# A change to a kernel

A Trainium2 kernel in Tile. Each change is traced through the code before it is run; then its result is given, and at the end why.

## The inputs

From the reference program:

~~~python
D_MODEL = 1024
BATCH = 1
SEQ = 1024
DEPTH = 1
MLA_HEADS = 8
MLA_Q_RANK = 384
MLA_KV_RANK = 256
MLA_NOPE = 64
MLA_ROPE = 32
MLA_V = 64
MLA_WIDTH = MLA_HEADS * MLA_V
ROPE_THETA = 10000.0
Q_BLOCK = 128
GLA_HEADS = 4
GLA_HEAD_K = 64
GLA_HEAD_V = 128
GLA_DK = GLA_HEADS * GLA_HEAD_K
GLA_DV = GLA_HEADS * GLA_HEAD_V
GLA_GATE_RANK = 16
GLA_GATE_NORMALIZER = 16.0
GLA_CHUNK = 64
PLE_DIM = 256
EPS = 1e-6
IN_SPLITS = (
    MLA_Q_RANK,
    MLA_KV_RANK,
    MLA_ROPE,
    MLA_WIDTH,
    GLA_DK,
    GLA_DK,
    GLA_DV,
    GLA_GATE_RANK,
    GLA_DV,
    D_MODEL,
    D_MODEL,
)
IN_WIDTH = sum(IN_SPLITS)
kernel_name = 'hybrid_mla_gla_gated_merge_ple'
_drawn_inputs = setup_inputs
def setup_inputs(seed: int = 0) -> dict:
    key = jax.random.key(seed)
    ks = jax.random.split(key, 24)
    f32 = jnp.float32
    def w(k, shape, fan_in):
        return jax.random.normal(k, shape, f32) * (fan_in ** -0.5)
    def gain(k, shape):
        return 1.0 + 0.02 * jax.random.normal(k, shape, f32)
    x = jax.random.normal(ks[0], (BATCH, SEQ, D_MODEL), f32)
    p = jax.random.normal(ks[1], (DEPTH, BATCH, SEQ, PLE_DIM), f32)
    offs = jax.random.randint(ks[2], (BATCH, 1), 0, 4096, dtype=jnp.int32)
    positions = offs + jnp.arange(SEQ, dtype=jnp.int32)[None, :]
    return {
        'x': x,
        'p': p,
        'positions': positions,
        'norm_in_g': gain(ks[3], (DEPTH, D_MODEL)),
        'w_in': w(ks[4], (DEPTH, D_MODEL, IN_WIDTH), D_MODEL),
        'q_norm_g': gain(ks[5], (DEPTH, MLA_Q_RANK)),
        'w_uq': w(ks[6], (DEPTH, MLA_Q_RANK, MLA_HEADS * (MLA_NOPE + MLA_ROPE)), MLA_Q_RANK),
        'kv_norm_g': gain(ks[7], (DEPTH, MLA_KV_RANK)),
        'w_ukv': w(ks[8], (DEPTH, MLA_KV_RANK, MLA_HEADS * (MLA_NOPE + MLA_V)), MLA_KV_RANK),
        'w_gk_up': w(ks[9], (DEPTH, GLA_GATE_RANK, GLA_DK), GLA_GATE_RANK),
        'b_gk': 0.1 * jax.random.normal(ks[10], (DEPTH, GLA_DK), f32),
        'gla_norm_g': gain(ks[11], (DEPTH, GLA_HEAD_V)),
        'w_mla_br': w(ks[12], (DEPTH, MLA_WIDTH, D_MODEL), MLA_WIDTH),
        'w_gla_br': w(ks[13], (DEPTH, GLA_DV, D_MODEL), GLA_DV),
        'w_out': w(ks[14], (DEPTH, D_MODEL, D_MODEL), D_MODEL),
        'w_ple': w(ks[15], (DEPTH, PLE_DIM, D_MODEL), PLE_DIM),
        'ple_norm_g': gain(ks[16], (DEPTH, D_MODEL)),
        'ple_gate_norm_g': gain(ks[17], (DEPTH, D_MODEL)),
        'w_ple_gate': w(ks[18], (DEPTH, D_MODEL, D_MODEL), D_MODEL),
        'final_norm_g': gain(ks[19], (D_MODEL,)),
    }
def setup_inputs(seed=0):
    import zlib
    import numpy as np
    out = dict(_drawn_inputs(seed))
    spreads = {}
    factors = {'norm_in_g': 4.885,
     'q_norm_g': 8.0,
     'kv_norm_g': 8.0,
     'b_gk': 4.464,
     'gla_norm_g': 29.001,
     'ple_norm_g': 50.168,
     'ple_gate_norm_g': 64.0,
     'final_norm_g': 8.024}
    for name, (base, spread) in spreads.items():
        noise = np.random.default_rng([zlib.crc32(name.encode()), seed]).standard_normal(out[name].shape)
        drawn = base * np.exp(spread * noise) if base else spread * noise
        out[name] = __import__('jax').numpy.asarray(drawn.astype(out[name].dtype))
    for name, factor in factors.items():
        out[name] = (out[name] * factor).astype(out[name].dtype)
    return out
~~~

## The kernel

This version passes the check below. Parts that the changes do not touch are left out, as marked.

~~~python
import math
import numpy as np
import concourse.bass as bass
import concourse.tile as tile
from concourse import mybir
F32 = mybir.dt.float32
F32R = mybir.dt.float32r
I32 = mybir.dt.int32
AF = mybir.ActivationFunctionType
ALU = mybir.AluOpType
PSUM = bass.MemoryType.PSUM
DRAM = bass.MemoryType.DRAM
P = 128
S = 1024
D = 1024
HALF = 512
# ... lines 17 to 24 stand in the diff
NVEC = 40
C_ID, C_GM, C_CM, C_RST, C_FREQ, C_SGN = 0, 128, 256, 1280, 1792, 1793
NCST = 1795
MAGIC = 12582912.0
TWO_PI = 2.0 * math.pi
def _pieces(v):
    a = np.float64(v)
    out = []
    for _ in range(2):
        m, e = math.frexp(a)
        p = math.ldexp(round(math.ldexp(m, 12)), e - 12)
        out.append(p)
        a = a - p
    out.append(float(np.float32(a)))
    return out
def hybrid_kernel(tc, a, out):
    nc = tc.nc
    from contextlib import ExitStack
    with ExitStack() as ctx:
        sp = ctx.enter_context(tc.tile_pool(name="slots", bufs=1))
        cp = ctx.enter_context(tc.tile_pool(name="cst", bufs=1))
        tp = ctx.enter_context(tc.tile_pool(name="tmp", bufs=NTMP))
        sm = ctx.enter_context(tc.tile_pool(name="small", bufs=4))
        dr = ctx.enter_context(tc.tile_pool(name="scratch", bufs=1, space=DRAM))
# ... lines 49 to 55 left out
        def alloc(dt=F32, name="t"):
            i = free.pop(0)
            t = pools[i >= NSLOT].tile([P, S], dt, tag=f"s{i}", name=uid(name))
            held[id(t)] = (i, t)
            return t
        def drop(*ts):
            for t in ts:
                if id(t) in held:
                    i, _ = held.pop(id(t))
                    free.append(i)
        def big(dt, name):
            return sp.tile([P, 8 * S], dt, tag="big", name=name)
        def t2(name, dt=F32):
            return tp.tile([P, HALF], dt, tag="t2", name=uid(name))
        def small(name, w, dt=F32, bufs=4):
            return sm.tile([P, w], dt, tag=f"{name}{w}", name=uid(name), bufs=bufs)
        def f(t):
            return t.bitcast(F32)
        def hs(h):
            return slice(h * HALF, (h + 1) * HALF)
        ident = cp.tile([P, P], F32, name="ident")
        ones = cp.tile([P, P], F32, name="ones")
        wm0 = cp.tile([P, NVEC + 128], F32, name="wm0")
# ... lines 79 to 86 left out
        def col(c):
            return vec[:, c : c + 1]
        def psum_pool(tags, ps):
            def get(tag, name="ps"):
                w, bufs = tags[tag]
                return ps.tile([P, w], F32, tag=tag, name=uid(name), bufs=bufs)
            return get
        def split(dst_hi, dst_lo, src, eng=None):
            nc.scalar.activation(dst_hi, src, AF.Copy)
            (eng or nc.vector).tensor_tensor(dst_lo, src, f(dst_hi), op=ALU.subtract)
        def split_gain(dst_hi, dst_lo, src, g):
            nc.scalar.activation(dst_hi, src, AF.Copy, scale=g)
            nc.vector.scalar_tensor_tensor(dst_lo, src, g, f(dst_hi), op0=ALU.mult, op1=ALU.subtract)
        def load_w(src, w, eng=None):
            raw = alloc(F32, "wr")
            nc.sync.dma_start(raw[:, :w], src)
            hi = alloc(F32R, "wh")
            lo = hi[:, HALF:S] if w <= HALF else alloc(F32R, "wl")
# ... lines 105 to 107 left out
        def mm3(ps, lh, ll, rh, rl, first, last, more=False):
            nc.tensor.matmul(ps, lh, rh, start=first, stop=False, skip_group_check=more)
            nc.tensor.matmul(ps, lh, rl, start=False, stop=False, skip_group_check=more)
            nc.tensor.matmul(ps, ll, rh, start=False, stop=last, skip_group_check=more)
        def halves(xh, xl):
            return lambda kt, h: (xh[kt][:, hs(h)], xl[kt][:, hs(h)])
        def pair(t):
            return t[:, 0:HALF], t[:, HALF:S]
        def bank(get, hi, lo, w, c0, kts, x, h, evict, tag="d"):
            ps = get(tag, "d")
            n = len(kts)
            for i, kt in enumerate(kts):
                c = slice(c0 + kt * w, c0 + kt * w + w)
                mm3(ps[:w], hi[:, c], lo[:, c], *x(kt, h), i == 0, i == n - 1)
            evict(h, ps)
        def stream(get, jobs, x, primed=None, ahead=1, order=None):
            order = order or [(n, h) for n in range(len(jobs)) for h in range(2)]
            ws, todo = {}, list(dict.fromkeys(n for n, _ in order))
            if primed:
                ws[todo.pop(0)] = primed
            def fetch():
                if todo:
                    n = todo.pop(0)
                    ws[n] = load_w(jobs[n][0], jobs[n][1] * jobs[n][2])
            while len(ws) < ahead:
                fetch()
            yield
            left = dict.fromkeys(range(len(jobs)), 2)
            for n, h in order:
                src, w, nk, evict = jobs[n]
                if left[n] == 2:
                    fetch()
                bank(get, *ws[n], w, 0, range(nk), x, h, evict)
                left[n] -= 1
# ... lines 142 to 158 stand in the diff
                    sums[n] = alloc(F32, "ws")
                s1, s2 = sums[n][:, :W], sums[n][:, W:]
                ws[n, j] = alloc(F32R, "sw")
                if j == 0:
                    nc.gpsimd.tensor_tensor(s1, a21, a22, op=ALU.add)
                    nc.gpsimd.tensor_tensor(s2, s1, a11, op=ALU.subtract)
                    nc.gpsimd.tensor_tensor(a21, a11, a21, op=ALU.subtract)
# ... lines 166 to 187 stand in the diff
                elif j == 1:
                    st["v"] = t2("v")
                    nc.vector.tensor_tensor(st["v"], st["b"], st["e"], op=ALU.add)
                elif j == 3:
                    w_, z = t2("w"), t2("z22")
                    st["u"] = w_
# ... lines 194 to 220 stand in the diff
            nc.vector.tensor_scalar(v, ss, 1.0 / n, EPS, op0=ALU.mult, op1=ALU.add)
            yi = small("ny", w, I32)
            nc.vector.tensor_scalar(yi, v.bitcast(I32), 1, None, op0=ALU.logical_shift_right)
            nc.vector.tensor_scalar(yi, yi, -1, 1597463007, op0=ALU.mult, op1=ALU.add)
            y = yi.bitcast(F32)
            for it in range(3):
# ... lines 227 to 230 left out
                nc.vector.scalar_tensor_tensor(o, t, 1.5, y, op0=ALU.add, op1=ALU.mult)
                y = o
        def newton1(dst, s1, s2, n):
            v = small("mv", 1)
            nc.vector.tensor_scalar(v, s1, s2, 0.5 / n, op0=ALU.add, op1=ALU.mult)
            yi = small("my", 1, I32)
            nc.vector.tensor_scalar(yi, v.bitcast(I32), 1, None, op0=ALU.logical_shift_right)
            nc.vector.tensor_scalar(yi, yi, -1, 1593268703 - 2**31, op0=ALU.mult, op1=ALU.add)
# ... lines 239 to 245 left out
        def rstd_rows(get, tag, acc, n, r):
            pr = get(tag, "ss")
# ... lines 248 to 250 left out
        def rstd_parts(r):
            rh, rl = small("rh", 8, F32R, bufs=2), small("rl", 8, bufs=2)
            nc.scalar.activation(rh, r, AF.Copy)
            nc.vector.tensor_tensor(rl, r, f(rh), op=ALU.subtract)
            return f(rh), rl
        def rstd_bcast(get, tag, parts, h):
            pb = get(tag, "rb")[:, :HALF]
            for i, r in enumerate(parts):
                dg = t2("dg", F32R)
                nc.vector.tensor_tensor(
                    dg.rearrange("p (t c) -> p t c", c=P),
                    ident.unsqueeze(1).to_broadcast([P, 4, P]),
# ... lines 263 to 267 left out
        d_e = [dr.tile([P, S], F32, name=f"d_e{m}") for m in range(8)]
        d_gm = [dr.tile([P, S], F32, name=f"d_gm{m}") for m in range(4)]
        d_ta = [dr.tile([P, S], F32, name=f"d_ta{m}") for m in range(8)]
# ... lines 271 to 276 stand in the diff
        def job(i, evict):
            return (a["w_in"][i * P : (i + 1) * P, :], P, 8, evict)
        rb = alloc(F32, "rb")
        kr = alloc(F32, "kr")
        gqkv = big(F32, "gqkv")
        gq = [gqkv[:, t * S : (t + 1) * S] for t in range(2)]
        gk = [gqkv[:, (2 + t) * S : (3 + t) * S] for t in range(2)]
# ... lines 284 to 290 stand in the diff
                def ev(h, ps):
                    nc.vector.scalar_tensor_tensor(gq[t][:, hs(h)], ps, 0.125, rb[:, hs(h)], op0=ALU.mult, op1=ALU.mult)
                return ev
            def ev_k(t):
# ... lines 295 to 302 stand in the diff
            nc.sync.dma_start(wm0, a["w_misc"][:, 0 : NVEC + 128])
            xq, xT = [[], []], []
# ... lines 305 to 351 stand in the diff
            gcst = alloc(F32, "gcst")
            nc.sync.dma_start(gcst[:, 0:HALF], a["cst"][:, C_RST : C_RST + HALF])
            nc.sync.dma_start(gcst[64:128, HALF : HALF + 256], a["w_gk_up"])
            rst = gcst[:, 0:HALF]
            wg = alloc(F32R, "wg")
            up, up_h, up_l, wgk = gcst[64:128, HALF : HALF + 256], wg[64:128, 0:256], wg[64:128, 256:512], wg[64:128, 512:768]
            split(up_h, up_l, up)
            for r, part in enumerate((up_h, up_l, up_h, up_l)):
                nc.sync.dma_start(f(wgk[16 * r : 16 * r + 16]), f(part[16 * r : 16 * r + 16]))
            gci = alloc(I32, "gci")
            nc.sync.dma_start(gci[:, :HALF], a["cmask"])
            gm16 = f(gci[:, HALF : HALF + P])
            nc.sync.dma_start(gm16, a["cst"][:, C_GM : C_GM + P])
            glow = alloc(F32R, "glow")
            nc.scalar.activation(glow[64:128], kr[64:128], AF.Copy)
            nc.vector.tensor_tensor(glow[96:128], kr[96:128], f(glow[96:128]), op=ALU.subtract)
            bt = [alloc(F32, f"b{t}") for t in range(2)]
            order = [(h, t) for h in range(2) for t in range(2)]
# ... lines 370 to 385 left out
            cs = [alloc(F32, "cs") for _ in range(2)]
            def rope_tables():
# ... lines 388 to 390 left out
                ang = alloc(F32, "ang")
# ... lines 392 to 394 left out
                kk = alloc(F32, "kk")
                for step in (2048.0, 1.0):
                    yield
                    nc.vector.tensor_scalar(kk, ang, 1.0 / (TWO_PI * step), MAGIC, op0=ALU.mult, op1=ALU.add)
                    nc.vector.tensor_scalar(kk, kk, MAGIC, None, op0=ALU.subtract)
                    for c in _pieces(TWO_PI * step):
                        yield
                        nc.vector.scalar_tensor_tensor(ang, kk, -c, ang, op0=ALU.mult, op1=ALU.add)
                pi_f = 3.1415925
                nc.vector.tensor_scalar(ang, ang, pi_f, -pi_f, op0=ALU.min, op1=ALU.max)
                nc.scalar.activation(cs[0], ang, AF.Sin, scale=0.5)
                nc.scalar.activation(cs[1], ang, AF.Sin, scale=fs[:, 1:2])
                nc.scalar.activation(kk[32:64], ang[32:64], AF.Sin, scale=fs[32:64, 2:3])
                nc.vector.tensor_tensor(cs[0], cs[0], cs[0], op=ALU.mult)
                yield
                nc.vector.tensor_scalar(cs[0], cs[0], -2.0, 1.0, op0=ALU.mult, op1=ALU.add)
                nc.vector.tensor_tensor(kr[0:32], kr[0:32], cs[0][0:32], op=ALU.mult)
                nc.vector.tensor_tensor(kk[0:32], kr[32:64], kk[32:64], op=ALU.mult)
                yield
                nc.vector.tensor_tensor(kr[0:32], kr[0:32], kk[0:32], op=ALU.add)
# ... lines 415 to 421 stand in the diff
            wv += [load_w(a["w_gv"][:, j * S : (j + 1) * S], S) for j in range(2, 4)]
            for tb in range(8):
                ps = get("d", "gv")
                for kt in range(8):
                    hi, lo = wv[kt // 2]
                    c = slice((kt % 2) * HALF, (kt % 2 + 1) * HALF)
                    xs = slice(tb % 4 * P, (tb % 4 + 1) * P)
                    xh_, xl_ = xin(kt, tb // 4)
                    mm3(ps, xh_[:, xs], xl_[:, xs], hi[:, c], lo[:, c], kt == 0, kt == 7)
                nc.scalar.activation(vtok(tb), ps, AF.Copy, scale=rx[:, tb : tb + 1])
                for _ in range(2):
                    next(rope, None)
            for hi, lo in wv:
                drop(hi, lo)
# ... lines 436 to 442 stand in the diff
                return gp.tile([P, P], F32, tag=f"st{t}", name=uid("st"), bufs=6)
            sg = [alloc(F32, f"sg{m}") for m in range(4)]
            getF = [get]
            def get_fill(*x):
                return getF[0](*x)
            def scaled(h, ps):
                z = t2("z")
                nc.vector.tensor_tensor(z, ps, rb[:, hs(h)], op=ALU.mult)
                return z
            def halved(h, ps):
                z = t2("z")
                nc.vector.scalar_tensor_tensor(z, ps, 0.5, rb[:, hs(h)], op0=ALU.mult, op1=ALU.mult)
                return z
            def ev_gg(m):
                def ev(h, ps):
                    z, th = halved(h, ps), t2("th")
                    nc.scalar.activation(th, z, AF.Tanh)
                    nc.vector.scalar_tensor_tensor(sg[m][:, hs(h)], th, 1.0, z, op0=ALU.add, op1=ALU.mult)
# ... lines 461 to 475 left out
            def ev_c(nm, n):
                lat[nm] = ([None] * n, [None])
                def of(j):
                    def ev(h, ps):
                        raw, acc_ = lat[nm]
# ... lines 481 to 500 left out
            def gla(t, h):
# ... lines 502 to 516 left out
                def rows(hd):
                    return slice(64 * hd, 64 * hd + 64)
                def cross(L, lt, rt):
                    for c in range(4):
                        for hd in range(2):
                            cs = slice(c * P, (c + 1) * P)
# ... lines 523 to 543 left out
                for c in range(4):
                    tb = 4 * h + c
                    for hd in range(2):
                        e0 = (2 * t + hd) * P
# ... lines 548 to 554 left out
                states = []
# ... lines 556 to 565 left out
                qe = g2("qe")
# ... lines 567 to 569 left out
                at = alloc(F32, "at")
                L = get("L", "L16")
# ... lines 572 to 604 left out
                for i, B in enumerate((8, 4, 2)):
                    r_ = level(B)
                    L = get("L", f"L{B}")
                    cross(L, r_, r_)
                    put(L, i)
                    yield
                dd, rq, rk = g2("dd"), g2("rq"), g2("rk")
                def v2(x):
                    return x.rearrange("p (n two) -> p n two", two=2)
# ... lines 614 to 621 left out
                nc.vector.tensor_tensor(v2(rk)[:, :, 1], v2(k)[:, :, 1], dd[:, 256:512], op=ALU.mult)
                L = get("L", "L1")
                cross(L, rk, rq)
                put(L, 3)
# ... lines 626 to 658 stand in the diff
                        nc.scalar.activation(junk[:, cs], os_[:, cs], AF.Square, accum_out=ss[:, hd * 4 + c : hd * 4 + c + 1])
                    oss.append(os_)
                drop(at)
                yield
# ... lines 663 to 665 left out
                for hd in range(2):
                    m = 2 * t + hd
                    os_ = oss[hd]
                    o4 = os_.rearrange("p (c n) -> p c n", c=4)
                    nc.gpsimd.tensor_tensor(o4, o4, rs[:, hd * 4 : hd * 4 + 4].unsqueeze(2).to_broadcast([P, 4, P]), op=ALU.mult)
                    pt = get("u", "oT")
# ... lines 672 to 678 stand in the diff
            jobs += [job(W_MA + m, ev_t(d_ta[m])) for m in range(5)]
            order = [(n, h) for n in range(12) for h in range(2)] + [(12, 1), (12, 0)]
            fill = stream(get_fill, jobs, xin, order=order)
            next(fill)
            def chain(t):
# ... lines 684 to 693 stand in the diff
        with tc.tile_pool(name="psS", bufs=1, space=PSUM) as psS:
            get = psum_pool({"d": (HALF, 4), "w": (HALF, 4)}, psS)
            getF[0] = get
            def tile_of(i, ev):
                return a["w_in"][i * P : (i + 1) * P, :], ev
            ts = [tile_of(W_MA + m, ev_t(d_ta[m])) for m in range(5, 8)]
            ts += [tile_of(W_MB, ev_t(d_tb[0]))]
            ts += [tile_of(W_CKV + j, ev_ckv(j)) for j in range(2)]
            ts += [tile_of(W_CQ + j, ev_cq(j)) for j in range(3)]
# ... lines 703 to 713 stand in the diff
                    nc.scalar.activation(r[n], r[n], AF.Copy, scale=col(V_IN + i + 4 * n))
                x11, x12, x21, x22 = (r[n][:, hs(h)] for n in range(2) for h in range(2))
                for q_ in tq:
                    q_.append(alloc(F32R, "tq"))
                nc.gpsimd.tensor_tensor(x11, x12, x11, op=ALU.subtract)
                nc.vector.tensor_tensor(x12, x22, x12, op=ALU.subtract)
                nc.gpsimd.tensor_tensor(x22, x22, x11, op=ALU.subtract)
                nc.vector.tensor_tensor(x21, x21, x22, op=ALU.subtract)
# ... lines 722 to 736 stand in the diff
                pass
            for q in range(7 * len(jobs)):
                next(pairs)
                j = q - 7 * (len(jobs) - 1)
                if j >= 0:
                    drop(*xs[j])
                if j == 3:
                    sg = [alloc(F32, f"sg{m}") for m in range(4)]
                    oh, ol = [], []
                    for m in range(4):
                        nc.sync.dma_start(sg[m], d_sg[m])
                        oh.append(alloc(F32R, "oh"))
                        ol.append(alloc(F32R, "ol"))
                        split(oh[m], ol[m], sg[m])
                        drop(sg[m])
            drop(rb)
            def finish_latent(get, t1_, t2_, nm, nfeat, gcol):
                raw, (acc_,) = lat[nm]
                n = len(raw)
# ... lines 756 to 760 left out
                for h in range(2):
                    pb = rstd_bcast(get, t2_, parts, h)
                    for j in range(n):
                        xs = raw[j][:, hs(h)]
                        nc.vector.scalar_tensor_tensor(xs, xs, col(gcol + j), pb, op0=ALU.mult, op1=ALU.mult)
                        split(ch[j][:, hs(h)], cl[j][:, hs(h)], xs)
                return ch, cl
            getB = []
            def ev_yb(m):
                def ev(h, ps):
                    tb_ = t2("tb")
                    nc.sync.dma_start(tb_, d_tb[m][:, hs(h)])
                    nc.vector.scalar_tensor_tensor(tb_, tb_, 1.0, ps, op0=ALU.add, op1=ALU.mult)
                    nc.sync.dma_start(d_zb[m][:, hs(h)], tb_)
                return ev
            yb = stream(lambda *x: getB[0](*x), [(a["w_gla_br"][m * P : (m + 1) * P, :], P, 4, ev_yb(m)) for m in range(8)], halves(oh, ol))
            kvh, kvl = finish_latent(get, "d", "d", "ckv", 256, V_KV)
            next(yb)
        with tc.tile_pool(name="psB", bufs=1, space=PSUM) as psB:
            get = psum_pool({"d": (HALF, 4), "S": (HALF, 3), "o": (HALF, 1)}, psB)
# ... lines 781 to 786 stand in the diff
            qh, ql = finish_latent(get, "o", "S", "cq", 384, V_Q)
            for _ in range(4):
                next(yb)
            qk = {}
            def rope_queries(g):
                hi, lo = load_w(a["w_qr"][g * P : (g + 1) * P, :], 384)
                def ev(h, ps):
                    t1, t_ = t2("rt"), t2("rt")
                    nc.vector.tensor_tensor(t1, ps, cs[0][:, hs(h)], op=ALU.mult)
                    nc.vector.tensor_tensor(t_[0:64], ps[64:128], cs[1][64:128, hs(h)], op=ALU.mult)
                    nc.vector.tensor_tensor(t_[64:128], ps[0:64], cs[1][0:64, hs(h)], op=ALU.mult)
                    nc.gpsimd.tensor_tensor(t1, t1, t_, op=ALU.add)
                    rh, rl = t2("rh", F32R), t2("rl", F32R)
                    split(rh, rl, t1)
                    for y, r_ in enumerate((rh, rl)):
                        nc.sync.dma_start(d_rq[g][y][:, hs(h)], f(r_))
                for h in range(2):
                    bank(get, hi, lo, P, 0, range(3), halves(qh, ql), h, ev)
                    yield
                drop(hi, lo)
            def make_pair(pr):
                hi, lo = load_w(a["w_qk"][pr * P : (pr + 1) * P, :], 640)
                yield
                for nm in ("qh", "ql", "kh", "kl"):
# ... lines 811 to 817 stand in the diff
                        nc.sync.dma_start(f(qk[nm, 2 * pr][64 + 16 * s_ : 80 + 16 * s_]), d_[s_])
                def ev(x):
                    def ev_(h, ps):
                        split(qk[x + "h", 2 * pr + 1][:, hs(h)], qk[x + "l", 2 * pr + 1][:, hs(h)], ps)
                    return ev_
                for x, c0, n, xh_, xl_ in (("q", 0, 3, qh, ql), ("k", 384, 2, kvh, kvl)):
                    for h in range(2):
                        bank(get, hi, lo, P, c0, range(n), halves(xh_, xl_), h, ev(x))
                        yield
                    for y in range(2):
                        nm = x + "hl"[y]
                        t0, t1 = f(qk[nm, 2 * pr]), f(qk[nm, 2 * pr + 1])
# ... lines 830 to 836 stand in the diff
                                    nc.sync.dma_start(t1[r + 16 * s_ : r + 16 * s_ + 16], d_[s_])
                drop(hi, lo)
            vp = big(F32R, "vp")
            for tb in range(8):
                ps = get("d", "v")
                hi, lo = wv_
                for kt in range(2):
                    c = slice(kt * HALF, (kt + 1) * HALF)
                    xs = slice(tb * P, (tb + 1) * P)
                    mm3(ps, kvh[kt][:, xs], kvl[kt][:, xs], hi[:, c], lo[:, c], kt == 0, kt == 1)
                v4 = vp[:, tb * S : (tb + 1) * S].rearrange("p (n two e) -> p n two e", two=2, e=64)
                split(v4[:, :, 0, :], v4[:, :, 1, :], ps.rearrange("p (n e) -> p n e", e=64))
            drop(*wv_)
            for _ in rope_queries(0):
                pass
            late_rope = rope_queries(1)
            first = make_pair(0)
            next(first)
            def scores(hn, hf, res):
# ... lines 856 to 863 left out
                for qb in range(4 * hf, 4 * hf + 4):
# ... lines 865 to 868 left out
                    nm = 3.0e38
                    for c0 in range(0, w, HALF):
                        c = slice(c0, min(w, c0 + HALF))
                        cw = c.stop - c0
                        st = get("S", "s")[:, :cw]
                        mm3(st, qh_[:, qs], ql_[:, qs], kh_[:, c], kl_[:, c], True, True)
                        low, nm = nm, small("nm", 1)
# ... lines 876 to 892 left out
            def weighted(hn, hf, pq, sl, rc4):
                pr, odd = divmod(hn, 2)
# ... lines 895 to 906 left out
                po = get("o", "o")
# ... lines 908 to 951 left out
            order = [(m, h) for h in range(2) for m in range(n_pre)] + [(m, h) for m in range(n_pre, 8) for h in range(2)]
            jobs = [(a["w_mla_br"][m * P : (m + 1) * P, :], P, 4, ev_ya(m)) for m in range(8)]
# ... lines 954 to 962 left out
            def embed():
# ... lines 964 to 972 left out
                for tb in range(8):
                    xs = slice(tb * P, (tb + 1) * P)
# ... lines 975 to 1000 left out
            prev = None
            for n in range(16):
                hn, hf = divmod(n, 2)
                if n % 4 == 2 and n < 14:
                    mk = make_pair(n // 4 + 1)
                    next(mk)
                pq = []
                wt = weighted(*prev) if prev is not None else iter(())
                per = 2 if hf == 0 else 1
                for i, _ in enumerate(scores(hn, hf, pq)):
                    if (n, i) in ((2, 1), (4, 3)):
                        next(late_rope)
                        if n == 4:
                            for _ in late_rope:
                                pass
                            drop(*cs)
                    for _ in range(per):
                        next(wt, None)
                    if next(mk, 0) == 0:
                        pump()
                for _ in wt:
                    pass
                if hf:
                    drop(*(qk[x, hn] for x in ("qh", "ql", "kh", "kl")))
# ... lines 1025 to 1031 stand in the diff
                    next(emb, None)
                if n > 12:
                    for h in range(2):
                        parts(n - 13, h)
                prev = (hn, hf, *pq)
            getC.append(get)
            parts(3, 0)
            next(ya)
            for n, _ in enumerate(weighted(*prev)):
                next(emb, None)
                if n >= 9 - n_pre:
                    next(ya)
            for _ in emb:
                pass
            parts(3, 1)
            drop(cmask)
        with tc.tile_pool(name="psC", bufs=1, space=PSUM) as psC:
            get = psum_pool({"d": (HALF, 5), "t": (HALF, 3)}, psC)
            getC.append(get)
# ... lines 1051 to 1057 left out
            def ev_x2(m):
                def ev(h, ps):
# ... lines 1060 to 1062 left out
                    xs = t2("xr")
# ... lines 1064 to 1068 left out
            def turn():
                m, h, xs = late.pop(0)
# ... lines 1071 to 1079 left out
            jobs = [(a["w_out"][m * P : (m + 1) * P, :], P, 8, ev_x2(m)) for m in range(8)]
# ... lines 1081 to 1089 left out
            r2 = []
# ... lines 1091 to 1102 left out
            def block(tb, b, c0, w, et):
# ... lines 1104 to 1106 left out
                for kt in range(8):
                    hi, lo = wpg[b][kt // per]
                    c = slice((kt % per) * bw + c0, (kt % per) * bw + c0 + w)
                    xs = slice(tb * P, (tb + 1) * P)
# ... lines 1111 to 1114 left out
                xq = x2m[:, tb, o : o + w]
# ... lines 1116 to 1130 left out
            for tb in range(8):
# ... lines 1132 to 1138 left out
                c0 = cut % HALF
# ... lines 1140 to 1154 left out
def _constants():
# ... lines 1156 to 1165 left out
    rows = np.arange(P)
# ... lines 1167 to 1174 left out
def _layout(inputs):
# ... lines 1176 to 1183 left out
    cq, ckv, kr, gm, gq, gk, gv, gl, gg, ma, mb = seg
    krs = np.concatenate([kr[16:], kr[:16]])
    w_misc = _tiles(w, np.concatenate([kr, krs, gl, gl, gl, gl]))
# ... lines 1187 to 1190 left out
    for pr in range(4):
        A, B = 2 * pr, 2 * pr + 1
        n = np.concatenate([np.arange(h * 96, h * 96 + 64) for h in (A, B)])
        kn = np.concatenate([np.arange(h * 128, h * 128 + 64) for h in (A, B)])
        parts.append(np.concatenate([_tiles(wq, n), _tiles(wkv, kn)], axis=1))
    o["w_qk"] = np.ascontiguousarray(np.concatenate(parts, axis=0))
    rows = [np.arange(h * 96 + 64 + s, h * 96 + 80 + s) for g4 in (0, 4) for s in (0, 16) for h in range(g4, g4 + 4)]
# ... lines 1198 to 1228 left out
~~~

## The check

Each version is built for the chip and then run in the instruction-level simulator with its race detector on. The run must end, and the outputs must be finite and agree with the reference within bounds. A version can fail by a data race, a semaphore race, a deadlock, NaN or inf, wrong values, a read of memory that it has not written, or a refusal by the build. The simulator fills memory that was never written with NaN and refuses most reads of bytes that still belong to an earlier tile. Tile gives a tile its slot at its first write; tiles of one tag take their slots in the order in which the code first writes them, while other ready work may be reordered; a deadlock over slots is found when the kernel is built.

## Change 1, to the kernel above

~~~diff
--- before.py
+++ after.py
@@ -17,8 +17,8 @@
 EPS = 1e-6
 HEADS = 8
 SCALE = (64 + 32) ** -0.5
-NSLOT = 35
-NMORE = 6
+NSLOT = 34
+NMORE = 5
 NTMP = 8
 NG = 9
 V_IN, V_Q, V_KV, V_BGK, V_GLA, V_PLE, V_PG, V_FIN = 0, 8, 11, 13, 15, 16, 24, 32
@@ -142,17 +142,20 @@
                 if not left[n]:
                     drop(*ws.pop(n))
                 yield
-        def strassen(get, jobs, xs, ahead=4, done=None):
+        def strassen(get, jobs, xs, ahead=4):
             raws, sums, ws, st = {}, {}, {}, {}
             W = HALF
+            order = [(0, j) for j in (0, 4, 6, 1, 2, 3, 5)]
+            order += [(n, j) for n in range(1, len(jobs)) for j in range(7)]
             def load(n):
                 if n < len(jobs):
                     raws[n] = [alloc(F32, "wr") for _ in range(2)]
                     for r, src in zip(raws[n], jobs[n][0]):
                         nc.sync.dma_start(r, src)
-            def prep(n, j):
-                if n >= len(jobs):
+            def prep(q):
+                if q >= len(order):
                     return
+                n, j = order[q]
                 r1, r2 = raws[n]
                 a11, a12, a21, a22 = r1[:, :W], r1[:, W:], r2[:, :W], r2[:, W:]
                 if j == 0:
@@ -166,22 +169,24 @@
                 if j == 6:
                     nc.gpsimd.tensor_tensor(a12, a12, s2, op=ALU.subtract)
                 split(*pair(ws[n, j]), (a11, s2, s1, a21, a12, a22, a12)[j])
-                if j == 5:
-                    drop(r2)
+                if q % 7 == 5:
+                    drop(raws[n][n > 0])
                     load(n + 1)
-                if j == 6:
-                    drop(raws.pop(n)[0], sums.pop(n))
+                if q % 7 == 6:
+                    drop(*raws.pop(n), sums.pop(n))
             def run(n, j):
-                b = "abcbadc"[j]
+                b = ("abcbadc" if n else "abcbydx")[j]
                 first = b not in st
                 if first:
                     st[b] = get("w", "w" + b)
                 hi, lo = pair(ws[n, j])
                 for i in range(4):
                     c = slice(i * P, (i + 1) * P)
-                    mm3(st[b], hi[:, c], lo[:, c], *pair(xs[j][i]), first and i == 0, i == 3, b != "d")
+                    mm3(st[b], hi[:, c], lo[:, c], *pair(xs[j][i]), first and i == 0, i == 3, b in "abc")
                 drop(ws.pop((n, j)))
                 _, ev1, ev2 = jobs[n]
+                def plus(t, b):
+                    nc.vector.tensor_tensor(t, st[b], t, op=ALU.add)
                 if j == 0:
                     st["e"] = t2("e")
                     nc.scalar.activation(st["e"], st["a"], AF.Copy)
@@ -194,27 +199,33 @@
                     nc.vector.tensor_tensor(w_, st["b"], st["e"], op=ALU.add)
                     nc.vector.tensor_tensor(z, st["c"], w_, op=ALU.add)
                     ev2(1, z)
+                    if not n:
+                        plus(st["v"], "c")
+                        plus(st["v"], "x")
+                        ev1(1, st["v"])
                 elif j == 4:
-                    ev1(0, st["a"])
+                    if n:
+                        ev1(0, st["a"])
+                    else:
+                        z = t2("z11")
+                        nc.vector.tensor_tensor(z, st["y"], st["e"], op=ALU.add)
+                        ev1(0, z)
                 elif j == 5:
-                    z = st["u"]
-                    nc.vector.tensor_tensor(z, st["d"], z, op=ALU.add)
-                    ev2(0, z)
-                elif j == 6:
-                    z = st["v"]
-                    nc.vector.tensor_tensor(z, st["c"], z, op=ALU.add)
-                    ev1(1, z)
+                    plus(st["u"], "d")
+                    ev2(0, st["u"])
+                elif n:
+                    plus(st["v"], "c")
+                    ev1(1, st["v"])
+                if j == order[7 * n + 6][1]:
                     st.clear()
             load(0)
             yield
             for q in range(ahead):
-                prep(*divmod(q, 7))
+                prep(q)
             yield
-            for q in range(7 * len(jobs)):
-                prep(*divmod(q + ahead, 7))
-                run(*divmod(q, 7))
-                if done:
-                    done(*divmod(q, 7))
+            for q, (n, j) in enumerate(order):
+                prep(q + ahead)
+                run(n, j)
                 yield
         def newton(dst, ss, n, w):
             v = small("nv", w)
@@ -271,6 +282,8 @@
         d_tb = [dr.tile([P, S], F32, name=f"d_tb{m}") for m in range(8)]
         d_rc = [dr.tile([1, HALF], F32, name=f"d_rc{n}") for n in range(16)]
         d_rq = [[dr.tile([P, S], F32, name=f"d_rq{g}{y}") for y in range(2)] for g in range(2)]
+        d_krt = dr.tile([P, S], F32, name="d_krt")
+        d_cs = [dr.tile([P, S], F32, name=f"d_cs{y}") for y in range(2)]
         d_sg = [dr.tile([P, S], F32, name=f"d_sg{m}") for m in range(4)]
         d_zb = [dr.tile([P, S], F32, name=f"d_zb{m}") for m in range(8)]
         W_GQ, W_GK, W_GG, W_GM, W_MA, W_CQ, W_CKV, W_MB = 0, 2, 4, 8, 12, 20, 23, 25
@@ -284,7 +297,7 @@
         def vtok(tb):
             return gqkv[:, 4 * S + tb * HALF : 4 * S + (tb + 1) * HALF]
         with tc.tile_pool(name="ps0", bufs=1, space=PSUM) as ps0:
-            get = psum_pool({"d": (HALF, 6), "u": (HALF, 2)}, ps0)
+            get = psum_pool({"d": (HALF, 7), "u": (HALF, 1)}, ps0)
             def ev_misc(h, ps):
                 nc.vector.tensor_tensor(kr[:, hs(h)], ps, rb[:, hs(h)], op=ALU.mult)
             def ev_q(t):
@@ -295,8 +308,6 @@
                 def ev(h, ps):
                     nc.vector.tensor_tensor(gk[t][:, hs(h)], ps, rb[:, hs(h)], op=ALU.mult)
                 return ev
-            jobs = [job(W_GQ + t, ev_q(t)) for t in range(2)]
-            jobs += [job(W_GK + t, ev_k(t)) for t in range(2)]
             pw = get("u", "warm")
             for _ in range(4):
                 nc.tensor.matmul(pw.rearrange("p (t c) -> p t c", c=P), ones_r, ones_r.unsqueeze(1).to_broadcast([P, 4, P]), start=True, stop=True)
@@ -305,47 +316,69 @@
             acc = [alloc(F32, "xacc"), alloc(F32, "xacc")]
             def xin(kt, h):
                 return pair(xq[h][kt])
-            first = stream(get, jobs, xin)
-            for k in range(8):
-                t = alloc(F32, "xT")
-                if k == 0:
-                    wr = alloc(F32, "wr")
-                    w0 = alloc(F32R, "wh"), alloc(F32R, "wl")
-                    for h in range(2):
-                        nc.sync.dma_start(t[:, hs(h)], a["xT"][0:P, hs(h)])
-                    nc.sync.dma_start(wr[:, 128:1024], a["w_misc"][:, NVEC + 128 : NVEC + 1024])
-                    split(w0[0][:, 0:128], w0[1][:, 0:128], wm0[:, NVEC : NVEC + 128])
+            w3 = [(alloc(F32, "wr"), alloc(F32R, "wh"), alloc(F32R, "wl")) for _ in range(3)]
+            src3 = [a["w_misc"][:, NVEC : NVEC + S]] + [job(W_GQ + t, None)[0] for t in range(2)]
+            ev3 = [ev_misc, ev_q(0), ev_q(1)]
+            ps3 = [[None, None] for _ in range(3)]
+            def load3(n, c0, c1):
+                raw, hi, lo = w3[n]
+                c = slice(c0, c1)
+                if n == 0 and c0 == 0:
+                    split(hi[:, c], lo[:, c], wm0[:, NVEC : NVEC + c1])
                 else:
-                    nc.sync.dma_start(t, a["xT"][k * P : (k + 1) * P, :])
-                for h in range(2):
-                    xq[h].append(alloc(F32R, f"x{h}{k}"))
-                    split_gain(*xin(k, h), t[:, hs(h)], col(V_IN + k))
-                if k == 0:
-                    split(w0[0][:, 128:1024], w0[1][:, 128:1024], wr[:, 128:1024])
-                    drop(wr)
-                xT.append(t)
-                if k == 1:
-                    next(first)
-                if k == 1:
-                    nc.sync.dma_start(ident, a["cst"][:, C_ID : C_ID + P])
-            for k in range(8):
+                    nc.sync.dma_start(raw[:, c], src3[n][:, c])
+                    split(hi[:, c], lo[:, c], raw[:, c])
+                if c1 == S:
+                    drop(raw)
+            def square(k):
                 if k < 2:
                     nc.scalar.activation(acc[k], xT[k], AF.Square)
                 else:
                     nc.scalar.activation(xT[k], xT[k], AF.Square)
                     eng = nc.gpsimd if k % 2 == 0 else nc.vector
                     eng.tensor_tensor(acc[k % 2], acc[k % 2], xT[k], op=ALU.add)
+                drop(xT[k])
+            for k in range(8):
+                t = alloc(F32, "xT")
+                for c in (hs(0), hs(1)) if k == 0 else (slice(0, S),):
+                    nc.sync.dma_start(t[:, c], a["xT"][k * P : (k + 1) * P, c])
+                if k == 0:
+                    load3(0, 0, P)
+                for h in range(2):
+                    xq[h].append(alloc(F32R, f"x{h}{k}"))
+                    split_gain(*xin(k, h), t[:, hs(h)], col(V_IN + k))
+                xT.append(t)
+                if k == 0:
+                    load3(0, P, S)
+                if k < 2:
+                    load3(k + 1, 0, 256)
+                if 0 < k < 3:
+                    load3(k, 256, S)
+                if k == 2:
+                    nc.sync.dma_start(ident, a["cst"][:, C_ID : C_ID + P])
+                for n in range(3):
+                    _, hi, lo = w3[n]
+                    for h in range(2):
+                        if k == 0:
+                            ps3[n][h] = get("d", "d")
+                        c = slice(k * P, (k + 1) * P)
+                        mm3(ps3[n][h], hi[:, c], lo[:, c], *xin(k, h), k == 0, k == 7)
+                if k:
+                    square(k - 1)
+            square(7)
+            first = stream(get, [job(W_GK + t, ev_k(t)) for t in range(2)], xin)
+            next(first)
             nc.vector.tensor_tensor(acc[0], acc[0], acc[1], op=ALU.add)
-            drop(*xT)
             rstd_rows(get, "u", acc[0], D, rx)
             drop(*acc)
             parts = rstd_parts(rx)
             for h in range(2):
                 pb = rstd_bcast(get, "u", parts, h)
                 nc.scalar.activation(rb[:, hs(h)], pb, AF.Copy)
-            for h in range(2):
-                bank(get, *w0, P, 0, range(8), xin, h, ev_misc)
-            drop(*w0)
+            for n in range(3):
+                for h in range(2):
+                    ev3[n](h, ps3[n][h])
+                drop(*w3[n][1:])
             for _ in first:
                 pass
             wv = [load_w(a["w_gv"][:, j * S : (j + 1) * S], S) for j in range(2)]
@@ -415,7 +448,10 @@
                 split(krt[0:32], krt[32:64], kr[0:32])
                 nc.scalar.activation(krt[64:96], f(krt[0:32]), AF.Copy, scale=0.5)
                 nc.scalar.activation(krt[96:128], f(krt[32:64]), AF.Copy, scale=0.5)
-                drop(ang, kk, kr)
+                nc.sync.dma_start(d_krt, f(krt))
+                for y in range(2):
+                    nc.sync.dma_start(d_cs[y], cs[y])
+                drop(ang, kk, kr, krt, *cs)
                 yield
             krt = alloc(F32R, "krt")
             rope = rope_tables()
@@ -436,7 +472,7 @@
         with tc.tile_pool(name="psG", bufs=1, space=PSUM) as psG:
             gctx = ExitStack()
             gp = gctx.enter_context(tc.tile_pool(name="gtmp", bufs=NG))
-            get = psum_pool({"d": (HALF, 2), "L": (S, 2), "o": (HALF, 1), "u": (HALF, 1)}, psG)
+            get = psum_pool({"d": (HALF, 3), "L": (S, 2), "u": (HALF, 1)}, psG)
             def g2(name, dt=F32):
                 return gp.tile([P, HALF], dt, tag="g2", name=uid(name))
             def state_tile(t):
@@ -626,33 +662,31 @@
                 yield
                 ss = small("gss", 8)
                 oss = []
-                prev = None
+                po = [get("L", "o") for _ in range(2)]
+                prev = {}
+                for c in range(4):
+                    tb = 4 * h + c
+                    cs = slice(c * P, (c + 1) * P)
+                    st = states[c]
+                    for part in range(2 if st is None else 3):
+                        for hd in range(2):
+                            k2 = hd ^ (part == 1)
+                            r, hc = rows(k2), slice(hd * HALF + c * P, hd * HALF + (c + 1) * P)
+                            e0 = (2 * t + hd) * P
+                            lt, rt = (at[r, hc], vtok(tb)[r, e0 : e0 + P]) if part < 2 else (qe[r, cs], st[r, :])
+                            i1 = nc.tensor.matmul(po[k2][:, hc], lt, rt, start=part < 2, stop=part == 2 or st is None or k2 != hd)
+                            if (k2, hd) in prev:
+                                tc.add_manual_dep(
+                                    i1.ins,
+                                    prev[k2, hd].ins.name,
+                                    mybir.DependencyInfo(mybir.DependencyClass.NoSync, mybir.DependencyReason.DATA),
+                                    reason="one group at a time in a bank",
+                                )
+                            prev[k2, hd] = i1
                 for hd in range(2):
-                    po = get("o", "o")
-                    e0 = (2 * t + hd) * P
-                    for c in range(4):
-                        tb = 4 * h + c
-                        cs = slice(c * P, (c + 1) * P)
-                        st = states[c]
-                        i1 = nc.tensor.matmul(
-                            po[:, cs],
-                            at[:, hd * HALF + c * P : hd * HALF + (c + 1) * P],
-                            vtok(tb)[:, e0 : e0 + P],
-                            start=True,
-                            stop=st is None,
-                        )
-                        if c:
-                            tc.add_manual_dep(
-                                i1.ins,
-                                prev.ins.name,
-                                mybir.DependencyInfo(mybir.DependencyClass.NoSync, mybir.DependencyReason.DATA),
-                                reason="one group at a time in a bank",
-                            )
-                        prev = i1
-                        if st is not None:
-                            prev = nc.tensor.matmul(po[:, cs], qe[rows(hd), cs], st[rows(hd), :], start=False, stop=True)
                     os_ = g2("os")
-                    nc.scalar.activation(os_, po, AF.Copy)
+                    nc.scalar.activation(os_, po[0][:, hs(hd)], AF.Copy)
+                    nc.vector.tensor_tensor(os_, po[1][:, hs(hd)], os_, op=ALU.add)
                     junk = t2("junk")
                     for c in range(4):
                         cs = slice(c * P, (c + 1) * P)
@@ -672,7 +706,6 @@
                     for c in range(4):
                         nc.tensor.transpose(pt[:, c * P : (c + 1) * P], os_[:, c * P : (c + 1) * P], ident)
                     nc.vector.scalar_tensor_tensor(sg[m][:, hs(h)], pt, col(V_GLA), sg[m][:, hs(h)], op0=ALU.mult, op1=ALU.mult)
-                    nc.sync.dma_start(d_sg[m][:, hs(h)], sg[m][:, hs(h)])
                 yield
             jobs = [job(W_GG + m, ev_gg(m)) for m in range(4)]
             jobs += [job(W_GM + m, ev_gm(m)) for m in range(4)]
@@ -684,10 +717,29 @@
                 for h in range(2):
                     yield from gla(t, h)
             next(fill)
-            for n, _ in enumerate(zip(chain(0), chain(1))):
-                if n not in (5, 16):
+            def load_x(i):
+                raw[i] = [alloc(F32, "xr") for _ in range(2)]
+                for n in range(2):
+                    nc.sync.dma_start(raw[i][n], a["xT"][(i + 4 * n) * P : (i + 4 * n + 1) * P, :])
+            def keep(t):
+                for m in (2 * t, 2 * t + 1):
+                    nc.sync.dma_start(d_sg[m], sg[m])
+                    drop(sg[m])
+                drop(bt[t])
+            raw = {}
+            one, two, lag = chain(0), chain(1), 7
+            for n in range(22 + lag):
+                if n < 22:
+                    next(one)
+                if n >= lag:
+                    next(two)
+                if n not in (8, 10, 12, 14, 17, 20, 23):
                     next(fill)
-            drop(*bt, gci, *sg)
+                if n == 22:
+                    keep(0)
+                    load_x(0)
+                    load_x(1)
+            drop(gci)
             gctx.close()
             pools[1] = ctx.enter_context(tc.tile_pool(name="slots2", bufs=1))
             free.extend(range(NSLOT, NSLOT + NMORE))
@@ -703,11 +755,6 @@
             ts += [tile_of(W_MB + m, ev_t(d_tb[m])) for m in range(1, 8)]
             jobs = [((p_[0], q_[0]), p_[1], q_[1]) for p_, q_ in zip(ts[::2], ts[1::2])]
             tq = [[], [], [], []]
-            raw = {}
-            def load_x(i):
-                raw[i] = [alloc(F32, "xr") for _ in range(2)]
-                for n in range(2):
-                    nc.sync.dma_start(raw[i][n], a["xT"][(i + 4 * n) * P : (i + 4 * n + 1) * P, :])
             def operand_sums(i):
                 r = raw.pop(i)
                 for n in range(2):
@@ -722,15 +769,19 @@
                 for q_, x in zip(tq, (x11, x22, x12, x21)):
                     split(*pair(q_[i]), x)
                 drop(*r)
-            for i in range(4):
-                load_x(i)
+            load_x(2)
+            load_x(3)
+            keep(1)
             xs = [xq[0][:4], tq[1], tq[0], tq[2], xq[0][4:], tq[3], xq[1][4:]]
             pairs = strassen(get, jobs, xs)
-            for i in range(4):
-                next(fill)
-                operand_sums(i)
+            next(fill)
+            operand_sums(0)
+            operand_sums(1)
+            next(fill)
+            operand_sums(2)
+            next(fill)
             next(pairs)
-            next(fill)
+            operand_sums(3)
             drop(*xq[1][:4])
             next(pairs)
             for _ in fill:
@@ -781,6 +832,9 @@
             getB.append(get)
             cmask = alloc(F32, "cm")
             nc.sync.dma_start(cmask, a["cst"][:, C_CM : C_CM + S])
+            cs = [alloc(F32, "cs") for _ in range(2)]
+            for y in range(2):
+                nc.sync.dma_start(cs[y], d_cs[y])
             wv_ = load_w(a["w_v"], S)
             for _ in range(2):
                 next(yb)
@@ -811,7 +865,7 @@
                     for hn in (2 * pr, 2 * pr + 1):
                         qk[nm, hn] = alloc(F32R, nm)
                 for y, nm in enumerate(("kh", "kl")):
-                    nc.sync.dma_start(f(qk[nm, 2 * pr][64:96]), f(krt[32 * y : 32 * y + 32]))
+                    nc.sync.dma_start(f(qk[nm, 2 * pr][64:96]), d_krt[32 * y : 32 * y + 32])
                 for y, nm in enumerate(("qh", "ql")):
                     d_ = d_rq[pr // 2][y].rearrange("(s h r) c -> h s r c", s=2, h=4)[2 * pr % 4]
                     for s_ in range(2):
@@ -830,7 +884,7 @@
                         nc.sync.dma_start(t0[0:64], t1[0:64])
                         for r in (0, 32):
                             if x == "k":
-                                nc.sync.dma_start(t1[r : r + 32], f(krt[64 + 32 * y : 96 + 32 * y]))
+                                nc.sync.dma_start(t1[r : r + 32], d_krt[64 + 32 * y : 96 + 32 * y])
                             else:
                                 d_ = d_rq[pr // 2][y].rearrange("(s h r) c -> h s r c", s=2, h=4)[2 * pr % 4 + 1]
                                 for s_ in range(2):
@@ -1025,7 +1079,7 @@
                     for _ in mk if hn % 2 else ():
                         pass
                 if n == 11:
-                    drop(*qh, *ql, *kvh, *kvl, krt)
+                    drop(*qh, *ql, *kvh, *kvl)
                     side.append(emb)
                     next(emb)
                 if n == 15:
~~~

### Trace

1. Hunks in order.
- `NSLOT` 35→34 and `NMORE` 6→5: two fewer 4 KiB slots.
- `strassen`: an `order` list; job 0 runs j = 0,4,6,1,2,3,5 with PSUM names a,b,c,b,y,d,x for j = 0 to 6; drops are keyed on `q % 7`.
- New DRAM tiles `d_krt`, `d_cs`.
- ps0 tags: d 7, u 1. The input phase becomes three projections accumulated k by k in six d banks.
- `rope_tables` spills krt and cs to DRAM.
- psG: d 3, L 2×S, u 1; tag "o" is gone.
- The GLA output uses two L tiles with 64-row matmuls.
- `d_sg` stores move to `keep`; the chains are staggered by `lag`.
- psS setup is reordered; psB reloads cs; `make_pair` reads `d_krt`.

2. PSUM totals. ps0: 7+1 = 8 banks. psG: 3 + 2·2 + 1 = 8 banks. psS: d 4 + w 4 = 8. All fit.

3. Strassen, job 0. The old xs order pairs operand j with `(a11, s2, s1, a21, a12, a22, a12)[j]`. At j=0, prep forms s1 = a21+a22, s2 = s1−a11, a21 = a11−a21. At j=6 it forms a12 = a12−s2.
Does moving j=6 early break j=4, which uses the original a12? Order 0,4,6 preps j=4 before j=6 modifies a12, and Tile orders the read before the write. j=1,2,3,5 use s2,s1,a21,a22, unchanged by j=6. That holds.

4. Drops for job 0. At q%7==5 the preparation is j=3, and `raws[0][False]` = r1 is dropped. After q=5 only j=5 (a22 in r2) remains; r1 held a11 and a12, used by 0,4,6, all earlier. j=3 uses a21 in r2. At q%7==6, `drop(*raws.pop(n), ...)` calls drop on both; `if id(t) in held` skips the one already dropped, unless its id was re-used. The tuple in `held` is popped, but raws keeps the object alive, so the id cannot be recycled. For n>0, index True = r2 is dropped at j=5, as before.
The allocation after `drop` in `load(n+1)` takes two slots with one freed, as before.

5. Strassen arithmetic, job 0. Names: j=0→a, 1→b, 2→c, 3→b, 4→y, 5→d, 6→x.
Original: e = copy of a (P0); a accumulates P0+P4 → ev1(0). b = P1; v = b+e at j=1; b then P1+P3; at j=3 w_ = b+e, z = c+w_ → ev2(1); u = w_. At j=5: d+u → ev2(0). At j=6: c accumulates P2+P6, c+v → ev1(1).
New: j=4: y + e = P4+P0 → ev1(0). j=6 run: `elif n` false, nothing. j=1: v = b+e. j=2: c = P2. j=3: z = P2+w_; then v + c + x = v+P2+P6 → ev1(1). j=5: d+u → ev2(0). All correct.
`st["v"]` and z are separate t2 tiles, and ev2(1,z) evaluates before.

6. PSUM w tag, bufs 4, job 0. First-use order: a(0), y(4), x(6), b(1), c(2), d(5). The fifth, c, takes a's slot: a's last read is the copy to e, earlier in code. The sixth, d, takes y's slot, whose last read is at j=4. Job 1 then: a, b and c can take the slots of x, b and c (each last read at j=3), d takes d's. Each release precedes in code order. No cycle.
`st.clear()` occurs at `order[7n+6][1]`: 5 for n=0, 6 otherwise.
Start flags: y, d, x, a each have one product with first at i==0. b at j=1 starts; at j=3 first is false, accumulating onto P1. c for n=0 has a single product. `skip_group_check` is `b in "abc"`, only a relaxation; y, d and x start and stop once.

7. t2 lifetimes: tag t2 with NTMP = 8 buffers. Job 0: e is allocated at q=0, last read at j=3 (q=5). Between: z11 (q1), whatever ev1(0) and `ev_t` allocate, v (q3), w, z22 (q5). In-between allocations: z11, evictions, v, w, z22. Job 0's members are `ev_t(d_ta[5])` and `ev_t(d_ta[6])`, whose body is left out. With one or two tiles per eviction: z11, +2, v, w, z22 = 6 after e, and the eviction tiles of ev2(1). The ninth request needs one of the eight released: e's last reader is `w_`, before z22's eviction. v, allocated after, is read after ev2(1): v, w, z22, +2, then ev1(1)'s +2, and u at j=5 is read after those: 7 to 8. Old order: v was live from j=1 to j=6 with w, z22, z-evictions of ev2(1), ev1(0), ev2(0), so the span was longer. No new pressure.
Does `done` have a caller? `strassen(get, jobs, xs)` passes none.

8. Input phase. `wm0` holds `w_misc[:, 0:NVEC+128]`; `src3[0]` = `w_misc[:, NVEC:NVEC+S]`, and `load3(0,0,P)` splits wm0's NVEC.. columns 0..128. Then `load3(0,P,S)` loads `raw[:,128:1024]` and drops raw. At k=0 `load3(1,0,256)`; k=1: `load3(2,0,256)`, `load3(1,256,S)`; k=2: `load3(2,256,S)`.
Which columns do the matmuls read? At k=0, n=0,1,2 read columns 0:128 of w3[n]. For n=2 at k=0, w3[2] columns 0:256 are first written at k=1, because `if k < 2: load3(k+1, 0, 256)` at k=0 loads only n=1. The code order is `for n in range(3)` inside the k loop with no guard on n, so `mm3(ps3[2][h], hi[:, 0:128], lo[:, 0:128], ...)` at k=0 is traced before `load3(2, 0, 256)`.

9. Is that closed anywhere? w3[2] is `(alloc(F32,"wr"), alloc(F32R,"wh"), alloc(F32R,"wl"))`; `alloc` only calls `.tile`, which writes nothing. `load3` is the only writer of those tiles in the printed lines: calls are (0,0,P), (0,P,S), then (k+1,0,256) for k=0 → n=1, k=1 → n=2, and (k,256,S) for k=1 and k=2. Recheck: k=0, k+1 = 1; k=1, k+1 = 2. So n=2 has no bytes when its k=0 matmul is traced. Columns for k=1: n=1 reads 128:256, loaded at k=0; n=2 reads 128:256, loaded at k=1 before the loop; k=2 reads 256:384, loaded by `load3(1,256,S)` at k=1 and `load3(2,256,S)` at k=2. Only the pair (k=0, n=2) is early.
Tile tracks dependencies from traced accesses, so the later split becomes a write after that read; it cannot supply the data. The tile has no write before its first read, and the slots are at first use: memory never written.

10. Remaining places, briefly. Slots for xT/x: `square(k-1)` drops each xT after use; its in-place square follows the split reads. ps3 holds six d banks, and `first` takes the seventh; the warm tile shares u. `rstd_rows` uses u with one buffer, sequential.
GLA: 64-row operands `at[r, hc]` and `vtok(tb)[r, ...]` share partitions, and qe, st rows(hd) do too. po[k2] collects row tile k2 only, so each row group has its own L tile, two banks each, ordered by the manual dependency within a bank. For hd=k2: part 0 start then stop at part 2; the part 1 product uses k2 = 1−hd with stop true. The sum po[0]+po[1] covers 128 rows: two SBUF/PSUM operands, one in PSUM. Legal.
`krt`: `d_krt` is written after the last krt write, read via DRAM. The `cs` loop variable in `gla` is local. `keep(0)` at n=22 follows chain 0's 22 steps; the zip's old length is not printed, so that count stays open.

11. Weighing. The read at k=0 of w3[2] occurs on every schedule, at the kernel's start. It is not a race, since Tile sees the read first. The simulator meets unwritten bytes: a read of memory never written. The forecast is that this comes first, with the rest of the change sound as far as printed.

Verdict before the run: it reads memory that it has not written, or goes out of bounds (chance of passing: 4 in 100).

### Result

The version read memory that it had not written, or went out of bounds.

~~~text
RuntimeError: Attempt to read data for sbuf tensor wh_13_163 (id: 25) accessed memory that's uninitialized
~~~

## Trying a fix

Step 8 found this fault, and step 9 confirmed that nothing closes it. The message's uninitialized `wh_13_163` is likely the `wh` of `w3[2]`, read at k = 0 over columns 0:128. A repair must issue `load3(2, 0, 256)` before that read, leaving the three accumulations intact.

~~~diff
--- before.py
+++ after.py
@@ -351,6 +351,7 @@
                 if k == 0:
                     load3(0, P, S)
-                if k < 2:
-                    load3(k + 1, 0, 256)
+                if k == 0:
+                    load3(1, 0, 256)
+                    load3(2, 0, 256)
                 if 0 < k < 3:
                     load3(k, 256, S)
~~~

Both first pieces are now written before the k = 0 products. The second pieces, columns 256:1024, still arrive at k = 1 and k = 2, before the k = 2 products need them. No slot is added and no drop moves. The remaining risk lies in what the early stop hid: two fewer slots, the staggered chains and the spilled tiles. The 26 `fill` steps do add up, as 1 + 22 + 3, so passing is more likely than not. Chance of passing: 77 in 100.

The patched version gave wrong values.

~~~text
output 0 (1, 1024, 1024): relative error 3.776e-01 (under 2e-2 is asked for); farthest at (0, 694, 46): -13.949281692504883 for 16.897314071655273
~~~

### A second try, on top of the first

The first try was right: the uninitialized read is gone, and a fault that it hid now shows. The message gives relative error 3.776e-01 against 2e-2. In `run`, the change turned `elif j == 6:` into `elif n:`. The chain names j = 0, 1, 3, 4 and 5, so for every job with n > 0 both j = 2 and j = 6 reach that branch. At j = 2 it adds `st["c"]`, which holds only product 2, to `st["v"]` and evicts it. At j = 6 bank c holds products 2 and 6 and is added again, so `ev1(1, ...)` gets product 2 twice. Step 5 followed job 0 alone, where n = 0 skips the branch. The branch must run once, at j = 6, as c is complete only then; job 0 evicts at j = 3.

~~~diff
--- before.py
+++ after.py
@@ -214,5 +214,5 @@
                     plus(st["u"], "d")
                     ev2(0, st["u"])
-                elif n:
+                elif n and j == 6:
                     plus(st["v"], "c")
                     ev1(1, st["v"])
~~~

Each job with n > 0 now evicts its first tile's second half once, as v plus products 2 and 6, and job 0 keeps its own path. The patch only removes early additions and evictions, so slots and banks stay as they were in a run that ended without a race. The new 64-row GLA sums, the six-bank input phase and the spills check out as printed. What remains is another value fault under this one, in or beside left-out lines. Chance of passing: 92 in 100.

The patched version passed the check.

The pass confirms that the early read and the doubled product were the only faults this check met; the patched version was not run on a chip. Both edits cure: one moves a missing load ahead of its reader, the other restores one update and eviction per job. Given up is loading triple 2's first piece a trip later, at `k == 1`. The slot cuts, staggered chains and spills passed together; none was tested alone.

## Why change 1 failed

The rule that decides the first fault, that unwritten memory may as a rule not be read, comes from the check. Before the change, `w0` was split at `k == 0` and its matmuls ran after the k loop, and `stream` called `load_w` for a whole job before `bank` read it. On a chip, by the code, the matmul would use whatever the slot held and leave that product in the accumulation behind `gq[1]` (not run).

The second fault falls under the check's bound on values: for a job with n above 0, the update of `st["v"]` from bank c and its eviction have to run once, after the last product in bank c. A read of a bank between its products is not wrong in itself: j = 1 and j = 3 make such reads of banks b and c on purpose. Dependency tracking orders the extra update but cannot tell that it is unwanted. Before the change, `elif j == 6:` protected these lines, and j = 2 reached no branch. The jobs concerned are 1 to 7.

The trace in hindsight. Step 8 decided the first run, and step 9 ruled out another writer.

Step 11 is false in "the rest of the change sound as far as printed": the second run gave wrong values with the first fault gone. Step 5 ends "All correct" after checking job 0 alone, and the branch that it notes as "false, nothing" for j = 6 was never tried with n above 0 at j = 2. The third run, with that one line patched, passed.

Step 7 guessed at eviction bodies left out. Step 10 left the chain lengths open; the patched version ends its run with 22 steps for each chain.

To carry over. When per-operand loads are folded into a k loop that feeds several matmul groups, list for each group, at every trip and first of all at the first, which earlier line wrote the columns it reads. When a special case reshapes an `elif` chain, list which indices reach the final branch for the ordinary case.
